# A change to a kernel

A Trainium2 kernel in raw Bass. Each change is traced through the code before it is run; then its result is given, and at the end why.

## The inputs

From the reference program:

~~~python
D_MODEL = 1024
BATCH = 1
SEQ = 256
DEPTH = 2
N_MIXERS = 2
N_HEADS = 16
HEAD_DIM = D_MODEL // N_HEADS
BLOCK_Q = 128
POOL_WINDOWS = (2, 4, 8, 16)
N_POOL_GROUPS = len(POOL_WINDOWS)
POOL_GROUP = D_MODEL // N_POOL_GROUPS
D_FF = 2816
PLE_DIM = 256
EPS = 1e-6
CHUNK = 64
Q_BLOCK = 128
ROPE_THETA = 10000.0
LN_EPS = 1e-5
RMS_EPS = 1e-6
DN_ALPHA = (2 * DEPTH) ** 0.25
DN_BETA = (8 * DEPTH) ** -0.25
N_MLA = (DEPTH + 1) // 2
N_DSA = DEPTH // 2
MLA_HEADS = 8
MLA_NOPE = 128
MLA_ROPE = 64
MLA_V = 128
MLA_Q_RANK = 384
MLA_KV_RANK = 256
MLA_IN = MLA_Q_RANK + MLA_KV_RANK + MLA_ROPE
DSA_HEADS = 8
DSA_HEAD_DIM = D_MODEL // DSA_HEADS
IDX_HEADS = 8
IDX_DIM = 64
DSA_TOPK_MAX = 256
DSA_HD = DSA_HEADS * DSA_HEAD_DIM
DSA_IN = 3 * DSA_HD + IDX_HEADS * IDX_DIM + IDX_DIM + IDX_HEADS
PEER_HEADS = 8
PEER_NKEYS = 128
PEER_EXPERTS = PEER_NKEYS * PEER_NKEYS
PEER_QDIM = 256
PEER_TOPK = 16
PEER_TOK_BLOCK = 128
_drawn_inputs = setup_inputs
def setup_inputs(seed=0):
    out = dict(first_inputs(seed))
    for name, value in second_inputs(seed + 1).items():
        if name != "x":
            out[name + "_2"] = value
    return out
def setup_inputs(seed=0):
    import zlib
    import numpy as np
    out = dict(_drawn_inputs(seed))
    spreads = {}
    factors = {'q_norm': 3.008,
     'k_norm': 3.19,
     'norm_ple': 3.528,
     'mla_q_norm_2': 8.0,
     'mla_kv_norm_2': 8.0}
    for name, (base, spread) in spreads.items():
        noise = np.random.default_rng([zlib.crc32(name.encode()), seed]).standard_normal(out[name].shape)
        drawn = base * np.exp(spread * noise) if base else spread * noise
        out[name] = __import__('jax').numpy.asarray(drawn.astype(out[name].dtype))
    for name, factor in factors.items():
        out[name] = (out[name] * factor).astype(out[name].dtype)
    return out
~~~

## The kernel

This version passes the check below. Parts that the changes do not touch are left out, as marked.

~~~python
import numpy as np
from contextlib import ExitStack, contextmanager
import concourse.bass as bass
from concourse import mybir
F32 = mybir.dt.float32
F32R = mybir.dt.float32r
U32 = mybir.dt.uint32
ALU = mybir.AluOpType
ACT = mybir.ActivationFunctionType
AX_X = mybir.AxisListType.X
P = 128
D = 1024
T = 256
TB = T // P
KD = D // P
DEPTH = 2
# ... lines 17 to 20 left out
EPS, LN_EPS = 1e-6, 1e-5
ALPHA = (2 * DEPTH) ** 0.25
Q_RANK, KV_RANK, ROPE = 384, 256, 64
H2 = 8
IDX = 64
KEEP = min(256, T // 4)
NK = 128
K16 = 16
# ... lines 29 to 36 left out
HOT = 4
# ... lines 38 to 47 left out
A_XN, A_SQ = 28672, 30720
# ... lines 49 to 54 left out
E_Q, E_SK, E_S = 0, 4096, 28672
# ... lines 56 to 73 left out
KEPT_MLA = 3 + 1 + DEPTH + 1
# ... lines 75 to 91 left out
ITEMS = TB * H2
PICKS = ITEMS * K16
ROW_RING, DIAG_RING, GROUP = 9, 8, 2
COPIES_MLA, COPIES_UP = 16, 96
PIECES, FIRST_SLOT, DOUBLED = 9, 3, 16
def topk_plan():
    pieces = []
    for n in range(ITEMS):
# ... lines 100 to 103 left out
    pieces += [(7, ITEMS - 1), (8, ITEMS - 1)]
    plan = [[] for _ in range(FIRST_SLOT)] + [pieces[2 * u:2 * u + 2] for u in range(DOUBLED)]
    plan += [[q] for q in pieces[2 * DOUBLED:]]
    return plan + [[]] * (2 * H2 + NK - len(plan))
TOPK = topk_plan()
# ... lines 109 to 114 stand in the diff
    def __init__(self, eng, start=()):
        self.eng, self.at, self.step, self.i = eng, dict(start), {}, None
# ... lines 117 to 119 left out
    def after(self, sem, n=1):
        self.at[sem.name] = self.at.get(sem.name, 0) + n
        return self.value(sem)
# ... lines 123 to 126 left out
        self.step = {s.name: n for s, n in steps}
# ... lines 128 to 134 left out
        self.i, self.step = None, {}
def program(nc, stream, x_in_dram, consts, stickc, poolc, scalec, ropec, lnc, subkeys, out):
    with ExitStack() as ctx:
# ... lines 138 to 140 left out
        arena = ctx.enter_context(nc.sbuf_tensor("arena", [P, ARENA], F32))
        first_hot = ctx.enter_context(nc.sbuf_tensor("first_hot", [P, HOT, 4, NK], F32))
        second_hot = ctx.enter_context(nc.sbuf_tensor("second_hot", [P, HOT, 4, NK], F32))
# ... lines 144 to 151 left out
        def sb(name, shape, dt=F32):
            return ctx.enter_context(nc.sbuf_tensor(name, shape, dt))
        def sem(name):
            return ctx.enter_context(nc.semaphore(name))
        x = sb("x", [P, TB, D])
# ... lines 157 to 159 left out
        small = sb("small", [P, 96])
        stats = sb("stats", [P, 48])
        pad = sb("pad", [P, 2048])
# ... lines 163 to 165 left out
        ps = ctx.enter_context(nc.psum_tensor("ps", [P, 8, 512], F32))
# ... lines 167 to 170 left out
        x_in, consts_in, stick_in, pool_in, rope_in, ln_in, subkeys_in = (
            sem(n) for n in ("x_in", "consts_in", "stick_in", "pool_in", "rope_in", "ln_in", "subkeys_in"))
        act_step = sem("act_step")
        dve_step = sem("dve_step")
        x_ready = sem("x_ready")
        stat_ready = sem("stat_ready")
        mean_ready = sem("mean_ready")
        var_ready = sem("var_ready")
        rstd_ready = sem("rstd_ready")
        rows_ready = sem("rows_ready")
# ... lines 181 to 223 left out
        out_done = sem("out_done")
# ... lines 225 to 227 left out
        query_kept = sem("query_kept")
        score_kept = sem("score_kept")
# ... lines 230 to 236 left out
        up_used = sem("up_used")
        ident = cst[:, IDENT:IDENT + P]
        iota = cst[:, IOTA:IOTA + P]
        def area(at, n):
            return arena[:, at:at + n]
        def tok(at, n):
            return area(at, TB * n).rearrange("p (b n) -> p b n", b=TB)
        def blk(at, n, w=T):
            return area(at, n * w).rearrange("p (k t) -> p k t", k=n)
        def acc(s, n=D):
            return ps[:, 4 * s:4 * s + 4, :].rearrange("p (b h) c -> p b (h c)", b=TB)[:, :, 0:n]
        diag, sq = tok(A_XN, P), tok(A_SQ, D)
        xT = blk(A_XN, KD)
        q_tok, k_tok, v_tok = tok(A_Q, D), tok(A_K, D), tok(A_V, D)
        qT, kT = blk(A_QT, KD), blk(A_KT, KD)
        silu, prod = blk(A_FFN, 2), blk(A_FFN + 2 * T, 2)
        keep = arena[:, :].rearrange("p (c t) -> p c t", t=T)
# ... lines 254 to 259 stand in the diff
        token = sb("token", [P, TB])
        cell, experts = hot[:, 0, :].bitcast(U32), hot[:, 1, :]
        both_rows = nc.dram_tensor("both_rows", [NK * NK, 2 * D], F32)
        index = area(E_INDEX, PICKS).bitcast(U32)
        dots, gelus, gates, weights = (hot[:, n, :] for n in range(4))
        diags, row = blk(E_DIAG, DIAG_RING, NK), blk(E_ROWS, ROW_RING, 2 * D)
# ... lines 266 to 273 stand in the diff
            sp.dma_start(x[:, :, :], x_in_dram.rearrange("(b p) d -> p b d", b=TB)).then_inc(x_in, 16)
            for u in range(RAW):
                sp.dma_start(raw[:, u, :], stream[u]).then_inc(landed[u], 16)
            with sp.Fori(1, -(-N_MAIN // RAW)) as i:
# ... lines 278 to 286 stand in the diff
            pool.dma_start(cst[:, :], consts).then_inc(consts_in, 16)
            pool.wait_ge(consts_in, 16)
            def power(src, dst, n):
                pool.wait_ge(var_ready, t.after(var_ready))
                pool.tensor_tensor(small[:, dst:dst + n], small[:, src:src + n],
                                   cst[:, HALF:HALF + 1].broadcast_to([P, n]), ALU.pow).then_inc(rstd_ready, 1)
            def norm():
                for b in range(TB):
                    power(b, 16 + b, 1)
            def x_changed():
                pool.wait_ge(x_ready, t.after(x_ready, TB))
            def relay(f):
                first = f * PER_FFN
                def load(n):
# ... lines 301 to 303 left out
                    pool.dma_start(area(A_RELAY_IN + UNIT * s, UNIT),
# ... lines 305 to 307 left out
                for n in range(PER_FFN):
                    s = (first + n) % RELAY_OUT
                    pool.wait_ge(relay_turned, first + n + 1)
                    for a in range(4):
                        rows = both_rows[P * (first + n):P * (first + n) + P, T * a:T * a + T]
                        pool.dma_start(rows.rearrange("(c r) k -> r c k", r=32),
# ... lines 314 to 319 left out
            def blank(part):
                cells = gate_cells.rearrange("(n p f) o -> n p (f o)", p=P, f=4 * T)
                half = NK * NK * T // (P * 4 * T) // DEPTH
                for n in range(half * part, half * part + half):
                    pool.dma_start(cells[n], hot[:, :, :].rearrange("p n t -> p (n t)")).then_inc(blanked, 16)
            def scatter_gates():
                pool.wait_ge(blanked, NK * NK * T // (P * 4 * T) * 16)
                for n in range(ITEMS):
# ... lines 328 to 334 left out
            def load_gates(copies):
                rows = gate_cells.rearrange("(c i t) o -> c i (t o)", c=NK, i=NK)
                for b in range(TB):
                    pool.wait_ge(scattered[b], 16 * PICKS // TB)
                for c in range(NK):
                    if c >= GATE_RING:
                        pool.wait_ge(weighted, c - GATE_RING + 1)
                    pool.dma_start(hot[:, c % GATE_RING, :], rows[c]).then_inc(gates_in[c % GATE_RING], 16)
                    copy_up(copies[len(copies) * c // NK:len(copies) * (c + 1) // NK])
            def copy_up(units):
                for n in units:
                    if n >= 2:
                        pool.wait_ge(up_copied[n % 2], 16 * (n // 2))
                    pool.dma_start(both_rows[P * n:P * n + P, D:2 * D], stream[UP_1 + n]).then_inc(up_copied[n % 2], 16)
            def gather():
                for s in range(2):
# ... lines 351 to 356 stand in the diff
                            pool.wait_ge(up_used, p - ROW_RING + 1)
                        at = bass.IndirectOffsetOnAxis(ap=index[:, p:p + 1], axis=0)
                        pool.indirect_dma_start(row[:, p % ROW_RING, :], None, both_rows[:, :],
                                                at).then_inc(row_in[p % ROW_RING], 16)
            def stick_breaking():
                m = area(A_STICKC, PAIR).unsqueeze(1).broadcast_to([P, 2, PAIR])
# ... lines 363 to 371 left out
            for i in range(DEPTH):
                norm()
                relay(2 * i)
                x_changed()
                norm()
                if i == 0:
                    pool.dma_start(area(A_STICKC, STICK_COLS), stickc).then_inc(stick_in, 16)
                else:
                    pool.dma_start(area(A_POOLC, 2048), poolc).then_inc(pool_in, 16)
                    pool.dma_start(area(A_SCALE, D), scalec).then_inc(pool_in, 16)
                if i == 0:
                    power(32, 64, 32)
                    power(32, 64, 32)
                    pool.wait_ge(stick_in, t.after(stick_in, 16))
                    stick_breaking()
                x_changed()
                norm()
                relay(2 * i + 1)
                x_changed()
                norm()
# ... lines 392 to 394 left out
                x_changed()
            for i in range(DEPTH):
                at = M_ROPE if i == 0 else S_ROPE
                pool.dma_start(area(at, ROPE_COLS), ropec).then_inc(rope_in, 16)
                pool.dma_start(pad[:, :], lnc[2 * i]).then_inc(ln_in, 16)
                if i == 0:
                    power(0, 16, 4)
# ... lines 402 to 404 left out
                norm()
                pool.dma_start(area(E_SK, 2048), subkeys[i]).then_inc(subkeys_in, 16)
# ... lines 407 to 415 stand in the diff
                load_gates(range(COPIES_MLA, COPIES_MLA + COPIES_UP))
                norm()
                x_changed()
        @block.scalar
        def _(act):
            t = Tally(act, {unit_used.name: -SPLIT})
            units = [0]
            def step(ins):
                ins.then_inc(act_step, 1)
                act.wait_ge(act_step, t.after(act_step))
# ... lines 426 to 436 left out
            def squares(pending=0, first=False):
                for b in range(TB):
                    if first:
                        act.wait_ge(x_in, 16)
                    else:
                        act.wait_ge(x_ready, t.after(x_ready))
                    act.activation(sq[:, b, :], x[:, b, :], ACT.Square,
                                   accum_out=small[:, 8 + b:9 + b]).then_inc(stat_ready, 1)
# ... lines 445 to 471 left out
            def product_done():
                act.wait_ge(unit_used, t.value(unit_used))
# ... lines 474 to 478 left out
            def norm(g, pending=0, first=False):
                squares(pending, first)
                turned_high(G_NORM + KD * g)
# ... lines 482 to 517 left out
            def attention(sm_at, pt_at):
                sm, pT = blk(sm_at, H2, PAIR), blk(pt_at, H2, PAIR)
                for n in range(H2 + 2):
                    if n < H2:
                        act.wait_ge(max_ready, t.after(max_ready))
                        for b, (lo, hi) in enumerate(((0, P), (P, PAIR))):
                            ins = act.activation(sm[:, n, lo:hi], sm[:, n, lo:hi], ACT.Exp,
                                                 bias=stats[:, 2 * n + b:2 * n + b + 1],
                                                 accum_out=stats[:, 16 + 2 * n + b:17 + 2 * n + b])
                        ins.then_inc(e_done, 1)
                    if 1 <= n <= H2:
                        act.wait_ge(p_turned, t.after(p_turned))
# ... lines 530 to 537 stand in the diff
                                   accum_out=small[:, 10 + b:11 + b]).then_inc(stat_ready, 1)
            def exp_gates(n, at):
                act.wait_ge(best_ready, t.after(best_ready))
                e = gates[:, at:at + K16]
                act.activation(e, e, ACT.Exp, bias=stats[:, n:n + 1],
                               accum_out=stats[:, 16 + n:17 + n]).then_inc(gates_exp, 1)
            def keep_query(u, used):
                act.wait_ge(unit_used, used + u + 1)
                act.activation(area(E_Q + T * u, T), ps[:, 4 + u % 2, 0:T], ACT.Copy).then_inc(query_kept, 1)
            def keep_scores(h):
                act.wait_ge(scores_done, t.after(scores_done))
                act.activation(area(E_S + 512 * h, 512), ps[:, 6 + h % 2, :], ACT.Copy).then_inc(score_kept, 1)
            def gathered():
# ... lines 551 to 555 left out
                def diagonals(g):
                    act.wait_ge(weight_ready, g + 1)
                    for p in range(GROUP * g, GROUP * g + GROUP):
                        if p >= DIAG_RING:
                            act.wait_ge(up_used, p - DIAG_RING + 1)
                        act.activation(diags[:, p % DIAG_RING, :], ident, ACT.Copy,
                                       scale=weights[:, p:p + 1]).then_inc(diag_ready, 1)
                for u in range(Q_EARLY):
# ... lines 564 to 566 left out
                    if u % 2 == 0 and u:
                        keep_scores(u // 2 - 1)
# ... lines 569 to 574 stand in the diff
                            diagonals(K16 // GROUP * n + g - 1)
                        if g in (1, 3) and g // 2 < len(units):
# ... lines 577 to 584 left out
                    if n + 2 < ITEMS:
                        exp_gates(n + 2, K16 * (n + 2))
                diagonals(PICKS // GROUP - 1)
            for i in range(DEPTH):
                if i == 0:
                    squares(0, True)
# ... lines 591 to 593 left out
                else:
                    norm(4 * i, 2)
                ffn()
                norm(4 * i + 1)
                if i == 0:
# ... lines 599 to 604 left out
                    keep_turned(area(A_QT, 2048), range(4, 8), cst[:, QG:QG + 1])
                    keep_turned(area(A_KT, 2048), range(4), cst[:, KG:KG + 1])
# ... lines 607 to 613 left out
                norm(4 * i + 2, i)
                ffn()
                norm(4 * i + 3)
# ... lines 617 to 620 left out
            for i in range(DEPTH):
# ... lines 622 to 625 left out
                if i == 0:
# ... lines 627 to 633 left out
                    for c, (lo, hi) in enumerate(((0, Q_RANK), (Q_RANK, Q_RANK + KV_RANK))):
                        for b in range(TB):
                            ins = act.activation(sq[:, b, lo:hi], c_tok[:, b, lo:hi], ACT.Square,
                                                 accum_out=small[:, 8 + 2 * c + b:9 + 2 * c + b])
# ... lines 638 to 653 left out
                    for b in range(4):
                        ins = act.activation(area(A_QT + 512 * b, 512), ps[:, 4 + b, :], ACT.Copy)
                    ins.then_inc(acc_kept, 1)
                    split(2)
                    product_done()
                    for b in range(4):
                        ins = act.activation(area(A_KT + 512 * b, 512), ps[:, b, :], ACT.Copy)
# ... lines 661 to 663 left out
                    keep_turned(area(M_QRT, 1024), range(2))
                    attention(M_SM, M_PT)
                else:
# ... lines 667 to 677 left out
                    keep_turned(area(S_IT, 1024), range(2))
                    act.wait_ge(turned, t.after(turned))
                    act.activation(area(S_KIT, T), ps[:, 2, 0:T], ACT.Copy).then_inc(turned_kept, 1)
# ... lines 681 to 691 left out
                    keep_turned(area(A_QT, 2048), range(4))
                    keep_turned(area(A_KT, 2048), range(4, 8))
                    attention(S_SM, S_PT)
                split(KD)
                layer_norm()
# ... lines 697 to 703 stand in the diff
                    keep_query(u, used)
                    split()
# ... lines 706 to 710 left out
                for c in range(NK):
                    if c >= NK - ITEMS:
                        act.wait_ge(scores_taken, c - (NK - ITEMS) + 1)
# ... lines 714 to 728 left out
                layer_norm()
        @block.vector
        def _(dve):
# ... lines 732 to 734 left out
            def step(ins):
                ins.then_inc(dve_step, 1)
                dve.wait_ge(dve_step, t.after(dve_step))
# ... lines 738 to 744 left out
            def product_done(pending=0):
                dve.wait_ge(unit_used, t.at[hi_done.name] + pending - SPLIT)
            def variance(b, at, eps):
                dve.wait_ge(stat_ready, t.after(stat_ready))
                dve.tensor_scalar(small[:, b:b + 1], small[:, at + b:at + b + 1], 1.0 / D, eps, ALU.mult,
                                  ALU.add).then_inc(var_ready, 1)
# ... lines 751 to 770 left out
            def norm(g, pending=0, late=0):
                for b in range(TB):
                    variance(b, 8, EPS)
                    if b == 0 and pending == 1:
                        split()
                    dve.wait_ge(rstd_ready, t.after(rstd_ready))
                    dve.tensor_scalar(diag[:, b, :], ident, small[:, 16 + b:17 + b], None,
                                      ALU.mult).then_inc(rows_ready, 1)
                    if b < pending and pending > 1:
                        split()
                split(max(0, pending - TB) + late)
                turned_low(G_NORM + KD * g)
            def ffn():
# ... lines 784 to 811 left out
                for b in range(TB):
                    dve.scalar_tensor_tensor(x[:, b, :], acc(0)[:, b, :], 0.5, x[:, b, :], ALU.mult,
                                             ALU.add).then_inc(x_ready, 1)
            def head_norm(rows, scale, eps):
# ... lines 816 to 821 left out
                dve.tensor_scalar(small[:, 32:64], small[:, 32:64], scale, eps, ALU.mult,
                                  ALU.add).then_inc(var_ready, 1)
                split(4)
                dve.wait_ge(rstd_ready, t.after(rstd_ready))
                heads = flat.rearrange("p (h d) -> p h d", d=HD)
                dve.tensor_tensor(heads, heads, small[:, 64:96].unsqueeze(2).broadcast_to([P, 32, HD]),
                                  ALU.mult).then_inc(rows_ready, 1)
# ... lines 829 to 833 left out
            def stick_breaking():
# ... lines 835 to 840 left out
                for p in range(N_PAIRS):
# ... lines 842 to 846 left out
                    dve.scalar_tensor_tensor(soft[:, s, :], z, 0.0, ln[:, r, :], ALU.max,
                                             ALU.add).then_inc(soft_done, 1)
# ... lines 849 to 856 left out
            def rope(dst, src, ra, rb, at, half):
                n, h = src.shape[1], src.shape[2]
                cos, sin = (area(a, TB * half).rearrange("p (b d) -> p b d", b=TB).unsqueeze(2)
                            .broadcast_to([P, TB, h, half]) for a in at)
                x1, x2 = src[:, :, :, 0:half], src[:, :, :, half:2 * half]
                a1, a2 = ra[:, :, :, 0:half], ra[:, :, :, half:2 * half]
                b1, b2 = rb[:, :, :, 0:half], rb[:, :, :, half:2 * half]
# ... lines 864 to 867 left out
                dve.tensor_tensor(dst[:, :, :, 0:half], a1, b1, ALU.subtract)
                return dve.tensor_tensor(dst[:, :, :, half:2 * half], a2, b2, ALU.add)
# ... lines 870 to 872 left out
            def attention(sm_at, mask, scale):
                sm = blk(sm_at, H2, PAIR)
                parts = ((0, P), (P, PAIR))
                for n in range(H2 + 3):
                    if n < H2:
                        dve.wait_ge(s_done, t.after(s_done))
                        ins = dve.scalar_tensor_tensor(sm[:, n, :], ps[:, n % 4, 0:PAIR], scale, mask,
                                                       ALU.mult, ALU.add)
# ... lines 881 to 886 left out
                    if 1 <= n <= H2:
# ... lines 888 to 891 left out
                            ins = dve.tensor_scalar(sm[:, m, lo:hi], sm[:, m, lo:hi],
                                                    stats[:, 32 + 2 * m + b:33 + 2 * m + b], None, ALU.mult)
# ... lines 894 to 917 stand in the diff
                    xb = x[:, b, :]
                    step(dve.tensor_tensor(xb, xb, ln_g, ALU.mult))
                    dve.tensor_tensor(xb, xb, ln_b, ALU.add).then_inc(x_ready, 1)
# ... lines 921 to 923 left out
            for i in range(DEPTH):
                norm(4 * i, 3 * i, SPLIT * (1 - i))
                ffn()
                norm(4 * i + 1, 1)
                if i == 0:
# ... lines 929 to 934 left out
                    product_done(1)
                    for b in range(TB):
                        dve.tensor_tensor(x[:, b, :], acc(0)[:, b, :], x[:, b, :], ALU.add).then_inc(x_ready, 1)
                else:
# ... lines 939 to 942 left out
                    product_done(2)
                    for b in range(TB):
                        step(dve.tensor_tensor(sq[:, b, :], acc(0)[:, b, :], area(A_SCALE, D), ALU.mult))
                        dve.tensor_tensor(x[:, b, :], sq[:, b, :], x[:, b, :], ALU.add).then_inc(x_ready, 1)
                norm(4 * i + 2, i + 1)
                ffn()
                norm(4 * i + 3, 1)
                split(KD)
                dve.wait_ge(acc_kept, t.after(acc_kept))
                product_done(3)
                for b in range(TB):
                    step(dve.tensor_tensor(sq[:, b, :], acc(1)[:, b, :], sigma[:, b, :], ALU.mult))
                    dve.tensor_tensor(x[:, b, :], sq[:, b, :], x[:, b, :], ALU.add).then_inc(x_ready, 1)
            split(3)
            for i in range(DEPTH):
# ... lines 958 to 962 left out
                if i == 0:
# ... lines 964 to 975 left out
                    dve.tensor_scalar(small[:, 2:4], small[:, 10:12], 1.0 / KV_RANK, EPS, ALU.mult,
                                      ALU.add).then_inc(var_ready, 1)
                    dve.wait_ge(rstd_ready, t.after(rstd_ready))
# ... lines 979 to 982 left out
                    ins.then_inc(rows_ready, 1)
# ... lines 984 to 990 left out
                    rope(heads_of(M_ROT, H2, ROPE), heads_of(M_QR, H2, ROPE), heads_of(M_RA, H2, ROPE),
                         heads_of(M_RB, H2, ROPE), tables, 32).then_inc(rows_ready, 1)
# ... lines 993 to 997 left out
                else:
# ... lines 999 to 1010 left out
                    dve.tensor_copy(kid[:, :, IDX:P], kid[:, :, 0:IDX]).then_inc(rows_ready, 1)
                    split(KD)
                    dve.wait_ge(acc_kept, t.after(acc_kept))
                    rope(heads_of(S_QROT, H2, P), heads_of(A_Q, H2, P), heads_of(S_RA, H2, P),
                         heads_of(S_RB, H2, P), wide, 64).then_inc(rows_ready, 1)
                    relu, score = blk(S_RELU, 2, PAIR), area(S_IDX, PAIR)
                    def index_score(heads):
                        for h in heads:
                            dve.wait_ge(relu_done, t.after(relu_done))
                            for b, (lo, hi) in enumerate(((0, P), (P, PAIR))):
# ... lines 1021 to 1024 left out
                                else:
                                    ins = dve.scalar_tensor_tensor(score[:, lo:hi], r, w, score[:, lo:hi],
                                                                   ALU.mult, ALU.add)
# ... lines 1028 to 1034 left out
                    work, sel = area(S_W, PAIR), area(S_SEL, PAIR)
                    step(dve.tensor_tensor(work, score, area(S_ROPE + 128, PAIR), ALU.add))
                    dve.wait_ge(acc_kept, t.after(acc_kept))
                    rope(heads_of(S_KROT, H2, P), heads_of(A_K, H2, P), heads_of(S_RA, H2, P),
                         heads_of(S_RB, H2, P), wide, 64).then_inc(rows_ready, 1)
# ... lines 1040 to 1051 left out
                layer_norm()
                turned_ln()
                finish_x()
                p1 = pad[:, X_P1:X_P1 + T]
                ca, cb = pad[:, X_CA:X_CA + T], pad[:, X_CB:X_CB + T]
                eq = pad[:, X_P0:X_P0 + 2 * T].rearrange("p (k a) -> p k a", a=K16)
                key = pad[:, X_I1:X_I1 + 2 * K16]
                val, best, idx_f, ab_f = rank[:, 0:32], rank[:, 32:48], rank[:, 48:80], rank[:, 80:112]
                idx_u, pos, ab_u = rank_u[:, 0:32], rank_u[:, 32:48], rank_u[:, 48:80]
                grid = lambda a: a.rearrange("p (a b) -> p a b", a=K16)
                row16 = lambda a: a.unsqueeze(1).broadcast_to([P, K16, K16])
# ... lines 1063 to 1075 stand in the diff
                def first8_at(n):
                    for f in range(2):
# ... lines 1078 to 1089 left out
                def second8_at(n):
# ... lines 1091 to 1094 left out
                    step(dve.tensor_tensor(grid(ca), col16(val[:, 0:16]), row16(val[:, 16:32]), ALU.add))
# ... lines 1096 to 1108 left out
                def decode(n):
                    step(dve.tensor_tensor(eq, i16.unsqueeze(1).broadcast_to([P, 2 * K16, K16]),
                                           ab_f.unsqueeze(2).broadcast_to([P, 2 * K16, K16]), ALU.is_equal))
                    for f in range(2):
                        half = eq[:, K16 * f:K16 * f + K16, :]
                        ins = dve.tensor_tensor(half, half, row16(idx_f[:, K16 * f:K16 * f + K16]), ALU.mult)
                    step(ins)
                    step(dve.tensor_reduce(key.rearrange("p (f k) -> p f k", f=2),
                                           eq.rearrange("p (f k) a -> p f k a", f=2), AX_X, ALU.add))
                    c = picks_of(n)
                    if i == 1:
                        dve.scalar_tensor_tensor(index[:, c], key[:, K16:2 * K16], float(NK), key[:, 0:K16],
                                                 ALU.mult, ALU.add).then_inc(index_ready, 1)
# ... lines 1122 to 1130 left out
                def merge(n, half):
                    mine, h, b = picks_of(n), n // TB, n % TB
                    first = slice(column(b), column(b) + K16 * h)
                    sums = pad[:, X_G:X_G + K16]
                    for lo in (0, 4) if h else ():
                        if h > 4:
                            for k in range(8 * half + lo, 8 * half + lo + 4):
                                k_ = mine.start + k
                                ins = dve.scalar_tensor_tensor(
                                    pad[:, X_CA:X_CA + K16 * h], experts[:, first], experts[:, k_:k_ + 1],
                                    gates[:, first], ALU.is_equal, ALU.mult, accum_out=sums[:, k:k + 1])
                                step(ins)
                        else:
                            at = mine.start + 8 * half + lo
                            same = pad[:, X_CA:X_CA + 4 * K16 * h].rearrange("p (k e) -> p k e", k=4)
# ... lines 1146 to 1149 left out
                            step(dve.tensor_reduce(sums[:, 8 * half + lo:8 * half + lo + 4], same, AX_X, ALU.add))
                    if half and h:
                        dve.tensor_tensor(weights[:, mine], gates[:, mine], sums, ALU.add).then_inc(value_ready, 1)
                    elif half:
# ... lines 1154 to 1160 left out
                def rows_gathered():
# ... lines 1162 to 1165 left out
                    x_rows = tok(E_XP, D)
                    dve.wait_ge(x_ready, TB * (4 * DEPTH + 3))
# ... lines 1168 to 1171 left out
                    def dot(p, b):
                        dve.wait_ge(row_in[p % ROW_RING], 16 * (p // ROW_RING + 1))
                        dve.scalar_tensor_tensor(
                            row[:, p % ROW_RING, 0:D], row[:, p % ROW_RING, 0:D], 1.0, x_rows[:, b, :], ALU.mult, ALU.mult,
                            accum_out=dots[:, p:p + 1]).then_inc(dot_done, 1)
                    split()
                    for piece in chain[:7]:
# ... lines 1179 to 1186 stand in the diff
                                chain[k % 7](1 + k // 7)
                            elif 0 < n < ITEMS - 2 and k % 2 == 0 and k < 14:
# ... lines 1189 to 1192 left out
                            if k in (3, 7) and k // 4 < len(units):
                                split()
# ... lines 1195 to 1201 stand in the diff
                                              accum_out=token[:, 0:1]))
                step(dve.tensor_scalar(token[:, 1:2], token[:, 0:1], float(P), None, ALU.add))
# ... lines 1204 to 1221 left out
                for c in range(NK - RING):
                    split()
                    if c + RING + 2 < NK:
                        weigh_chunk(c + RING + 2)
# ... lines 1226 to 1232 stand in the diff
            units = [0]
            def unit():
# ... lines 1235 to 1245 left out
            def rows(set_, n_units, n=D, fresh=True, at=0, then={}):
# ... lines 1247 to 1259 left out
            def turn(blocks, bank):
                for n, src in enumerate(blocks):
# ... lines 1262 to 1267 left out
            def turn_x(product=False):
                for b in range(TB):
                    pe.wait_ge(rows_ready, t.after(rows_ready))
# ... lines 1271 to 1279 left out
            def norm():
                turn_x(True)
# ... lines 1282 to 1391 left out
            for i in range(DEPTH):
# ... lines 1393 to 1395 left out
                if i == 0:
# ... lines 1397 to 1401 left out
                    pe.wait_ge(rows_ready, t.after(rows_ready))
                    turn_rows(q_tok, range(4, 8))
                    pe.wait_ge(acc_kept, t.after(acc_kept))
                    pe.wait_ge(rows_ready, t.after(rows_ready))
# ... lines 1406 to 1442 left out
            for i in range(DEPTH):
                if i == 0:
                    pe.wait_ge(x_ready, t.after(x_ready, TB))
# ... lines 1446 to 1448 left out
                if i == 0:
                    c_tok, krd = tok(M_C, 704), tok(M_KRD, P)
                    rows(0, KD, 704)
                    pe.wait_ge(rows_ready, t.after(rows_ready))
# ... lines 1453 to 1481 left out
                    pe.wait_ge(rows_ready, t.after(rows_ready))
# ... lines 1483 to 1490 left out
                else:
                    qiT, kiT = blk(S_IT, 4), area(S_KIT, T)
                    def turn_indexer():
                        pe.wait_ge(acc_kept, t.after(acc_kept))
                        pe.wait_ge(rows_ready, t.after(rows_ready))
# ... lines 1496 to 1509 left out
                    rows(0, KD, 584)
                    rows(1, KD, fresh=False, then={3: turn_indexer})
                    pe.wait_ge(turned_kept, t.after(turned_kept, 3))
                    rows(0, KD, fresh=False, then={3: first_logits, 5: lambda: logits(range(4, H2))})
                    pe.wait_ge(relu_done, t.after(relu_done, 4))
                    rows(1, KD, fresh=False)
                    pe.wait_ge(acc_kept, t.after(acc_kept))
                    pe.wait_ge(rows_ready, t.after(rows_ready))
                    turn_rows(tok(S_QROT, D), range(4))
                    pe.wait_ge(acc_kept, t.after(acc_kept))
                    pe.wait_ge(rows_ready, t.after(rows_ready))
                    turn_rows(tok(S_KROT, D), range(4, 8))
                    pe.wait_ge(turned_kept, t.after(turned_kept, 8))
                    attention(S_SM, S_PT, lambda h: ((kT[:, h, :], qT[:, h, :]),))
                rows(0, KD, fresh=False)
# ... lines 1525 to 1533 left out
                def query(u):
                    if u >= 2:
                        pe.wait_ge(query_kept, 2 * H2 * i + u - 1)
                    expert_features(u % 2, u == 0)
                def scores(h):
                    if h == 0:
                        pe.wait_ge(subkeys_in, t.after(subkeys_in, 16))
                    pe.wait_ge(query_kept, 2 * H2 * i + 2 * h + 2)
                    if h >= 2:
                        pe.wait_ge(score_kept, H2 * i + h - 1)
# ... lines 1544 to 1546 left out
                                            queries[:, 2 * h + f, P * b:P * b + P], keys[:, 2 * h + f, :],
                                            start=True, stop=True)
                    ins.then_inc(scores_done, 1)
# ... lines 1550 to 1563 stand in the diff
                        if u % 2 == 0 and u:
                            scores(u // 2 - 1)
                    for n in range(ITEMS):
# ... lines 1567 to 1574 left out
                    use_rows(PICKS // GROUP - 1)
# ... lines 1576 to 1583 left out
                pe.wait_ge(query_kept, 2 * H2)
                pe.wait_ge(score_kept, H2)
# ... lines 1586 to 1597 left out
                def expert_down(j, last=False):
                    pe.wait_ge(eh_ready, t.after(eh_ready))
                    s = unit()
                    for b in range(TB):
                        for half in range(2):
                            ins = mm3(ps[:, 2 * b + half, :], a(j, P * b, P), w(s, 512 * half, 512), False, last,
# ... lines 1604 to 1689 left out
def _shape_tables():
# ... lines 1691 to 1704 left out
    for at, dim in ((0, ROPE), (512, P)):
        inv = np.float32(10000.0) ** (-np.arange(0, dim, 2, dtype=np.float32) / np.float32(dim))
        ang = np.arange(T, dtype=np.float32)[:, None] * inv[None, :].astype(np.float32)
        half = dim // 2
# ... lines 1709 to 1741 left out
~~~

## The check

Each version is built for the chip and then run in the instruction-level simulator with its race detector on. The run must end, and the outputs must be finite and agree with the reference within bounds. A version can fail by a data race, a semaphore race, a deadlock, NaN or inf, wrong values, a read of memory that it has not written, or a refusal by the build. The simulator fills memory that was never written with NaN and refuses most reads of bytes that still belong to an earlier tile.

## Change 1, to the kernel above

~~~diff
--- before.py
+++ after.py
@@ -109,6 +109,10 @@
 BEST_AT = [next(u for u in range(len(TOPK)) if (5, n) in TOPK[u]) for n in range(ITEMS)]
 EXP_AT = {BEST_AT[n] + 1: n for n in range(ITEMS)}
 GATE_RING = 4
+LAST_ITEMS = ([(h, b) for h in range(2) for b in range(TB)] +
+              [(h, b) for b in range(TB) for h in range(2, H2)])
+BLOCK_END = [max(n for n in range(ITEMS) if LAST_ITEMS[n][1] == b) for b in range(TB)]
+LN_SUMS, LN_ROOT, LN_ROWS = BLOCK_END[0] + 2, BLOCK_END[0] + 3, BLOCK_END[0] + 4
 E_INDEX, E_DIAG, E_ROWS, E_XP = 6144, 6400, 7424, 25856
 Q_EARLY = 5
 class Tally:
@@ -254,6 +258,7 @@
         stay, logw = blk(A_STAY, HEADS, PAIR), blk(A_LOGW, HEADS, PAIR)
         sigma = tok(A_Q, D)
         ln_g, ln_b = pad[:, 0:D], pad[:, D:2 * D]
+        ln_last = second_hot[:, :, :, :].rearrange("p a b c -> p (a b c)")
         N_PAIRS = HEADS // 2
         near = pad[:, 0:HOT * 4 * NK].rearrange("p (s n) -> p s n", n=NK)
         gate_cells = nc.dram_tensor("gate_cells", [NK * NK * T, 1], F32)
@@ -266,8 +271,8 @@
         def column(n):
             return PICKS // TB * (n % TB) + K16 * (n // TB)
         def item_units(n):
-            u = Q_EARLY + n
-            return [] if n % 2 or u >= 2 * H2 else [v for v in (u, u + 1) if v < 2 * H2]
+            u = Q_EARLY + 2 * n
+            return [v for v in (u, u + 1) if v < 2 * H2]
         block = ctx.enter_context(nc.Block())
         @block.sync
         def _(sp):
@@ -278,9 +283,10 @@
                 for s in range(RAW):
                     sp.wait_ge(unit_used, i * RAW + (s - RAW + 1))
                     sp.dma_start(raw[:, s, :], stream[i * RAW + s]).then_inc(landed[s], 16)
-            sp.wait_ge(x_ready, TB * (4 * DEPTH + 2 * DEPTH))
-            sp.dma_start(out.rearrange("(b p) d -> p b d", b=TB), x[:, :, :]).then_inc(out_done, 16)
-            sp.wait_ge(out_done, 16)
+            for b in range(TB):
+                sp.wait_ge(x_ready, TB * (4 * DEPTH + 2 * DEPTH) - TB + 1 + b)
+                sp.dma_start(out[P * b:P * b + P, :], x[:, b, :]).then_inc(out_done, 16)
+            sp.wait_ge(out_done, 16 * TB)
         @block.gpsimd
         def _(pool):
             t = Tally(pool)
@@ -351,6 +357,11 @@
                     pool.wait_ge(up_copied[s], 16 * NK // 2)
                 for n in range(ITEMS):
                     pool.wait_ge(index_ready, n + 1)
+                    if n == H2 - 1:
+                        pool.wait_ge(query_kept, 2 * 2 * H2)
+                        pool.dma_start(ln_last, lnc[2 * DEPTH - 1]).then_inc(ln_in, 16)
+                    if n == LN_ROOT:
+                        power(0, 16, 1)
                     for k in range(K16):
                         p = K16 * n + k
                         if p >= ROW_RING:
@@ -407,9 +418,7 @@
                 x_changed()
                 if i == 1:
                     gather()
-                    pool.dma_start(pad[:, :], lnc[2 * i + 1]).then_inc(ln_in, 16)
-                    norm()
-                    x_changed()
+                    power(1, 17, 1)
                     continue
                 scatter_gates()
                 pool.dma_start(pad[:, :], lnc[2 * i + 1]).then_inc(ln_in, 16)
@@ -530,8 +539,8 @@
                         act.activation(pT[:, n - 1, :], ps[:, 4 + (n - 1) % 2, 0:PAIR], ACT.Copy).then_inc(p_kept, 1)
                     if n >= 2:
                         heads_high(n - 2, 6 + n % 2)
-            def layer_norm():
-                for b in range(TB):
+            def layer_norm(blocks=range(TB)):
+                for b in blocks:
                     act.wait_ge(mean_ready, t.after(mean_ready))
                     act.activation(sq[:, b, :], x[:, b, :], ACT.Square,
                                    bias=small[:, 12 + b:13 + b],
@@ -569,6 +578,8 @@
                 exp_gates(0, 0)
                 for n in range(ITEMS):
                     units = item_units(n)
+                    if n == LN_SUMS:
+                        layer_norm([0])
                     for g in range(K16 // GROUP):
                         gelu(K16 // GROUP * n + g)
                         if n or g:
@@ -697,7 +708,7 @@
                 turned_ln(2 * i)
                 if i == 1:
                     gathered()
-                    layer_norm()
+                    layer_norm([1])
                     continue
                 used = t.value(unit_used)
                 for u in range(2 * H2):
@@ -894,24 +905,37 @@
                         ins.then_inc(p_ready, 1)
                     if n >= 3:
                         heads_low(n - 3, 6 + (n - 3) % 2)
-            def layer_norm(rows=False):
-                if rows:
-                    dve.wait_ge(up_used, PICKS)
-                else:
-                    product_done(1)
+            def sums(b):
+                step(dve.scalar_tensor_tensor(x[:, b, :], x[:, b, :], ALPHA, acc(0)[:, b, :], ALU.mult,
+                                              ALU.add, accum_out=small[:, 8 + b:9 + b]))
+                dve.tensor_scalar(small[:, 12 + b:13 + b], small[:, 8 + b:9 + b], -1.0 / D, None,
+                                  ALU.mult).then_inc(mean_ready, 1)
+            def centred(b):
+                dve.wait_ge(rstd_ready, t.after(rstd_ready))
+                return dve.tensor_scalar(x[:, b, :], x[:, b, :], small[:, 12 + b:13 + b], small[:, 16 + b:17 + b],
+                                         ALU.add, ALU.mult)
+            def layer_norm():
+                product_done(1)
                 for b in range(TB):
-                    step(dve.scalar_tensor_tensor(x[:, b, :], x[:, b, :], ALPHA, acc(0)[:, b, :], ALU.mult,
-                                                  ALU.add, accum_out=small[:, 8 + b:9 + b]))
-                    dve.tensor_scalar(small[:, 12 + b:13 + b], small[:, 8 + b:9 + b], -1.0 / D, None,
-                                      ALU.mult).then_inc(mean_ready, 1)
+                    sums(b)
                 dve.wait_ge(mean_ready, t.after(mean_ready, TB))
                 for b in range(TB):
                     variance(b, 10, LN_EPS)
-                    if b == 0 and not rows:
+                    if b == 0:
                         split()
-                    dve.wait_ge(rstd_ready, t.after(rstd_ready))
-                    dve.tensor_scalar(x[:, b, :], x[:, b, :], small[:, 12 + b:13 + b], small[:, 16 + b:17 + b],
-                                      ALU.add, ALU.mult).then_inc(rows_ready, 1)
+                    centred(b).then_inc(rows_ready, 1)
+            def last_sums(b):
+                dve.wait_ge(up_used, K16 * (BLOCK_END[b] + 1))
+                sums(b)
+                dve.wait_ge(mean_ready, t.after(mean_ready))
+            def last_variance(b):
+                variance(b, 10, LN_EPS)
+            def last_rows(b):
+                step(centred(b))
+                if b == 0:
+                    dve.wait_ge(ln_in, t.after(ln_in, 16))
+                step(dve.tensor_tensor(x[:, b, :], x[:, b, :], ln_last[:, 0:D], ALU.mult))
+                dve.tensor_tensor(x[:, b, :], x[:, b, :], ln_last[:, D:2 * D], ALU.add).then_inc(x_ready, 1)
             def finish_x():
                 dve.wait_ge(ln_in, t.after(ln_in, 16))
                 for b in range(TB):
@@ -1063,13 +1087,15 @@
                 col16 = lambda a: a.unsqueeze(2).broadcast_to([P, K16, K16])
                 i16 = cst[:, IOTA:IOTA + K16]
                 def scores_of(n):
-                    return area(E_S + T * n, T)
+                    return area(E_S + T * (n if i == 0 else TB * LAST_ITEMS[n][0] + LAST_ITEMS[n][1]), T)
                 def picks_of(n):
                     at = K16 * n if i == 1 else column(n)
                     return slice(at, at + K16)
                 def first8(n):
-                    if n % 2 == 0:
-                        dve.wait_ge(score_kept, H2 * i + n // 2 + 1)
+                    if i == 0 and n % 2 == 0:
+                        dve.wait_ge(score_kept, n // 2 + 1)
+                    elif i == 1:
+                        dve.wait_ge(score_kept, H2 + LAST_ITEMS[n][0] + 1)
                     for f in range(2):
                         ins = dve.max(val[:, 16 * f:16 * f + 8], scores_of(n)[:, NK * f:NK * f + NK])
                     step(ins)
@@ -1179,8 +1205,14 @@
                         piece(0)
                     for n in range(ITEMS):
                         units = item_units(n)
+                        if n == LN_SUMS:
+                            last_sums(0)
+                        elif n == LN_ROOT:
+                            last_variance(0)
+                        elif n == LN_ROWS:
+                            last_rows(0)
                         for k in range(K16):
-                            dot(K16 * n + k, n % 2)
+                            dot(K16 * n + k, LAST_ITEMS[n][1])
                             if k == 0:
                                 finish_gates(n)
                             if n == 0 and k < 14:
@@ -1195,7 +1227,9 @@
                     weigh(PICKS // GROUP - 1)
                 if i == 1:
                     rows_gathered()
-                    layer_norm(True)
+                    last_sums(1)
+                    last_variance(1)
+                    last_rows(1)
                     continue
                 dve.wait_ge(blanked, NK * NK * T // (P * 4 * T) * 16)
                 step(dve.scalar_tensor_tensor(p1[:, 0:P], ident, 1.0, iota, ALU.mult, ALU.mult,
@@ -1226,7 +1260,6 @@
                     chunk_low(c + RING)
                 split(RING - 1)
                 layer_norm()
-            finish_x()
         @block.tensor
         def _(pe):
             t = Tally(pe)
@@ -1550,14 +1583,14 @@
                 def rows_gathered():
                     def use_rows(g):
                         n = g // (K16 // GROUP)
+                        b = LAST_ITEMS[n][1]
                         for p in range(GROUP * g, GROUP * g + GROUP):
                             pe.wait_ge(diag_ready, p + 1)
                             pe.wait_ge(row_in[p % ROW_RING], 16 * (p // ROW_RING + 1))
                             for half in range(2):
-                                ins = pe.matmul(ps[:, 2 * (n % 2) + half, :], diags[:, p % DIAG_RING, :],
+                                ins = pe.matmul(ps[:, 2 * b + half, :], diags[:, p % DIAG_RING, :],
                                                 row[:, p % ROW_RING, D + 512 * half:D + 512 * half + 512],
-                                                start=n < 2 and p % K16 == 0,
-                                                stop=n >= ITEMS - 2 and p % K16 == K16 - 1)
+                                                start=n == b and p % K16 == 0, stop=n == BLOCK_END[b] and p % K16 == K16 - 1)
                             ins.then_inc(up_used, 1)
                     for u in range(Q_EARLY):
                         query(u)
~~~

### Trace

1. Hunks in order.
 - Constants: LAST_ITEMS, BLOCK_END, LN_SUMS, LN_ROOT and LN_ROWS.
 - `ln_last`: a flat view of `second_hot`.
 - `item_units`: two query units per item.
 - Sync: `out` is stored per block, on x_ready and out_done.
 - Pool gather: at n == 7 a load of `lnc[3]` into `ln_last` (ln_in); at n == LN_ROOT `power(0, 16, 1)`; afterwards `power(1, 17, 1)` replaces the pad load, `norm()` and `x_changed()`.
 - ACT: `layer_norm(blocks)`, called with [0] inside `gathered` and [1] after it. It writes `sq` and small 10, 11.
 - DVE: `sums`, `centred`, `last_*`; `scores_of`, `first8` and the dot block follow LAST_ITEMS; the last `finish_x` is removed.
 - PE: `use_rows` takes bank pair 2b, 2b+1 with new start and stop conditions.

2. Constants by hand. LAST_ITEMS 0..3 = (0,0),(0,1),(1,0),(1,1); 4..9 = (2..7, 0); 10..15 = (2..7, 1). BLOCK_END = [9, 15], so LN_SUMS = 11, LN_ROOT = 12 and LN_ROWS = 13. Item 0 is block 0 and item 1 is block 1, so `start=n == b and p % K16 == 0` opens each bank pair at the first pick of its block. The stops fall at items 9 and 15. Accumulation is sound.

3. PSUM. Does `sums(0)` at item 11 collide with PE? It reads `acc(0)[:, 0, :]`, banks 0 and 1. `last_sums` first waits `up_used >= 16*10 = 160`, which covers items 0..9. Items 10 and up write banks 2 and 3. Queries use banks 4 and 5 and scores 6 and 7. The PSUM page keeps hazards per bank and quadrant, so `dve.wait_ge(up_used, K16 * (BLOCK_END[b] + 1))` closes this.

4. Query units and score arrival. `item_units` gives n=0: 5,6; n=1: 7,8; n=4: 13,14; n=5: 15; n>=6: none. Does each head's score come before DVE needs it? `scores(u // 2 - 1)` shows the pattern for the early units: scores(h) follows unit 2h+2. Under it scores(2) comes at n=0, scores(3) at n=1 and scores(6) at n=4. DVE prepares item n+2 during item n, which agrees with `if n + 2 < ITEMS: exp_gates(n + 2, ...)` and with `0 < n < ITEMS - 2 and k % 2 == 0 and k < 14` (seven pieces of one item). Item 4 (head 2) is needed at n=2 and item 8 (head 6) at n=6. Head 7 is needed at n=7, after unit 15 at n=5. The lines emitting scores(7) are left out. In `first8`, `score_kept >= H2 + h + 1` names the right head.

5. Score addresses. `scores_of` for i=1 is E_S + 256*(2h + b), matching the layout of `keep_scores` (512 per head, block then half). `picks_of` stays item-ordered and `dot` takes the block from LAST_ITEMS, so index, gates and x rows agree.

6. Pool: the load into `ln_last`. Width is HOT*4*NK = 2048, equal to 2*D. The wait `query_kept >= 32` means every query unit of both layers has been copied from PSUM, so PE has finished with operands for those units. Could Pool hang there? Unit 15 belongs to item 5, and rows for items 5 and 6 were issued before item 7, so ACT can reach it. Uses of `second_hot` inside the left-out split code cannot be seen. DVE reads `ln_last` only after `dve.wait_ge(ln_in, t.after(ln_in, 16))`, in `last_rows(0)`.

7. Pool: `power(0, 16, 1)` before the rows of item 12. DVE issues `last_variance(0)` before the dots of item 12, and those of item 11 need rows that Pool has already issued. DVE's variance waits stat_ready from ACT's Square, which waits mean_ready from `last_sums(0)` at item 11. For `up_used >= 160` the last diagonals, group 79, come at ACT n=10, g=0, before its n=11. No cycle appears.

8. ACT: where does `layer_norm([0])` write? It runs `act.activation(sq[:, b, :], x[:, b, :], ACT.Square, ...)` at the top of ACT item 11. `sq = tok(A_SQ, D)` with A_SQ = 30720, so block 0 is arena columns 30720..31743. Previously both calls came after `gathered()`. What lives there in this phase? E_S = 28672 and eight heads of 512 end at 32768. Head 4 starts at 30720 and head 5 at 31232. So the Square overwrites the kept scores of heads 4 and 5.

9. Are those scores dead by item 11? Block 0 of heads 4 and 5 are items 6 and 7, long consumed. Block 1 of head 4 is item 12, prepared during DVE item 10. Block 1 of head 5 is item 13, at E_S + 256*11 = 31488..31743, prepared during DVE item 11. `last_sums(0)` sits at the top of item 11, before its k loop, and releases mean_ready. So `first8(13)`, whose `dve.max(val..., scores_of(n)...)` reads 31488..31743, comes in program order after the release. The Square's last 256 columns are exactly that range.

10. Is there any order between them? DVE's next wait on the Square's stat_ready is in `last_variance(0)` at item 12. `first8` waits only `score_kept >= H2 + 6`, met long before. At k=0 the dot for p=176 waits for a row whose gather waited `up_used >= 168`, covered by diagonals up to group 83, which ACT issued during item 10, before the Square. From about k=7 the chain through row, up_used and diag_ready (groups from 87 on come after the Square in ACT's queue) would order DVE behind it, but the first pieces of item 13 start near k=0. `finish_gates(11)` depends on exp_gates(11), also earlier in ACT's queue. The engine streams run in parallel and synchronise only through semaphores (the Trainium skill's big-picture page), so an ACT write and a DVE read of columns 31488..31743 are unordered.

11. Can the left-out piece line save it? Every item from 3 to 15 needs its seven pieces within one item of n = 1..13, and ACT's `exp_gates(13)` at the end of item 11 waits for best_ready. Item 13's pieces therefore fall in item 11. Even with the Square wholly first, item 13 would rank squared deviations instead of scores: wrong gates and experts. Block 1's Square, at 31744..32767, comes after `gathered()` and is harmless.

12. Remaining places. Sync's stores wait x_ready 23 and 24, and DVE raises them in block order through `last_rows`. out_done is awaited only at its full total of 32. `step(centred(b))` and the following `step` order DVE's own chain. The removed `x_changed()` on Pool goes with its removed `norm()`.

13. Weighing. The overlap of `sq` block 0 with the kept scores of item 13 is present on every run, with no semaphore between the write and the first read. A race detector should name it first; wrong values follow from the same overlap and rank second. PSUM order, slot counts and waits otherwise hold. The forecast is a data race between ACT's Square and DVE's maxima over the scores.

Verdict before the run: it fails with a data race (chance of passing: 6 in 100).

### Result

The version failed with a data race.

~~~text
RaceCondition: Single-core race (core 0)
READ(arena) without proper synchronization with prior op WRITE(arena) which is Activation instruction #1760, but this READ is only synchronized with Activation instructions through #1753.
Prior Instruction I-7098 : ACT Activation wait:S[mean_ready]>=7 out=[dt.float32@arena_set+30720:[[32768, 128], [1, 1024]], dt.float32@small_set+10:[[96, 128], [1, 1]]] in=[dt.float32@x_set:[[2048, 128], [1, 1024]], dt.float32@small_set+12:[[96, 128], [1, 1]], 1, 0] func=ActivationFunctionType.Square  update:S[stat_ready]++1
Current Instruction I-13195 : DVE Max wait:S[score_kept]>=14 out=[dt.float32@rank_set:[[112, 128], [1, 8]]] in=[dt.float32@arena_set+31488:[[32768, 128], [1, 128]]] 
~~~

## Trying a fix

Steps 8 to 10 found this: I-7098 is the Square over 30720..31743, released by mean_ready 7, and I-13195 is `first8(13)` at 31488. A repair can release the Square after item 13's pieces. Moving all three constants one item later does so.

~~~diff
--- before.py
+++ after.py
@@ -113,5 +113,5 @@
               [(h, b) for b in range(TB) for h in range(2, H2)])
 BLOCK_END = [max(n for n in range(ITEMS) if LAST_ITEMS[n][1] == b) for b in range(TB)]
-LN_SUMS, LN_ROOT, LN_ROWS = BLOCK_END[0] + 2, BLOCK_END[0] + 3, BLOCK_END[0] + 4
+LN_SUMS, LN_ROOT, LN_ROWS = BLOCK_END[0] + 3, BLOCK_END[0] + 4, BLOCK_END[0] + 5
 E_INDEX, E_DIAG, E_ROWS, E_XP = 6144, 6400, 7424, 25856
 Q_EARLY = 5
~~~

Item 13's seven pieces run in DVE item 11, before `last_sums(0)` at item 12. Items 14 and 15 read from 32000 and 32512, past the Square's end. The constants become 12, 13 and 14, all below 16, and Pool's `power` still waits on DVE work whose rows are already issued. The remaining risk is a second fault in left-out lines, such as a use of `second_hot`; it weighs little. Chance of passing: 85 in 100.

The patched version passed the check.

The patch cures the fault: the later release puts the reads of item 13's scores before the Square. The pass agrees with their falling in item 11, which the forecast states as fact although the lines that dispatch the pieces are left out. It gives up one item of overlap; the early block 0 norm stays. A Square output outside the kept scores would be another place to mend. The patched version was not run on a chip.

## Why change 1 failed

A write and a read of the same columns by two engines need a semaphore order, even when the write is a throwaway output. In the passing kernel ACT's `layer_norm()` came after `gathered()`, and DVE's `layer_norm(True)` waited for all picks, when the scores had been used. A chip could go wrong in the same way: engines synchronise only through semaphores, as the Trainium skill's big-picture page states, so DVE may rank squared deviations. No run on a chip shows it.

The trace in hindsight. Steps 8 to 10 decided it. Steps 4 and 9 to 11 placed item 13's preparation in item 11 while the lines dispatching the pieces are left out; the message confirms the pair but not the trip of the loop, and the patched version's pass agrees with that trip.

Step 10's "covered by diagonals up to group 83, which ACT issued during item 10" holds: pick 167 lies in group 83, issued at n = 10, g = 4.

Step 6 left uses of `second_hot` in unseen lines open; the patched version keeps `ln_last` there and passes, which settles it for the simulator. The unseen scores(7) is settled likewise.

To carry over. When a step is moved earlier into a loop, list the live range of every buffer it writes, its throwaway output included, and compare the columns with everything that the other engines may still read after the new release point, in the rest of the same trip as well as in later trips.
